# A change to a kernel

A Trainium2 kernel in raw Bass. Each change is traced through the code before it is run; then its result is given, and at the end why.

## The inputs

From the reference program:

~~~python
D_MODEL = 1024
BATCH = 1
SEQ = 256
DEPTH = 2
HEAD_DIM = 64
MIX_HALF = D_MODEL // 2
SGU_GROUPS = 4
SGU_WIDTH = MIX_HALF
SGU_GROUP_DIM = SGU_WIDTH // SGU_GROUPS
CHUNK = 128
DIFF_HEADS = MIX_HALF // (2 * HEAD_DIM)
DIFF_QK = DIFF_HEADS * 2 * HEAD_DIM
DIFF_V = DIFF_HEADS * 2 * HEAD_DIM
Q_BLOCK = 128
DIL_PAIRS = ((128, 1), (512, 4), (2048, 16))
DIL_GROUPS = len(DIL_PAIRS)
DIL_HEADS = MIX_HALF // HEAD_DIM
DIL_WIDTH = DIL_HEADS * HEAD_DIM
WIN_BLOCK = 128
CONV_WIDTH = MIX_HALF
CONV_K = 31
EVEN_IN = 2 * SGU_WIDTH + 2 * DIFF_QK + DIFF_V
ODD_IN = 2 * DIL_GROUPS * DIL_WIDTH + DIL_WIDTH + 2 * CONV_WIDTH
MIX_OUT = SGU_WIDTH + DIFF_V
N_EVEN = (DEPTH + 1) // 2
N_ODD = DEPTH // 2
N_EXPERTS = 16
N_EXPERT_GROUPS = 4
EXPERTS_PER_GROUP = N_EXPERTS // N_EXPERT_GROUPS
TOP_K = 2
EXPERT_FF = D_MODEL // 2
RMS_EPS = 1e-6
LN_EPS = 1e-5
kernel_name = 'hybrid_sgu_diffattn_dilated_conformer_moe'
~~~

The reference program's inputs, by name, type and shape:

~~~text
x: float32 [1, 256, 1024]
c: float32 [1, 1024]
norm1_g: float32 [2, 1024]
norm2_g: float32 [2, 1024]
ada_w: float32 [2, 1024, 6144]
ada_b: float32 [2, 6144]
ev_w_in: float32 [1, 1024, 2560]
ev_w_out: float32 [1, 1024, 1024]
sgu_ln_g: float32 [1, 512]
sgu_ln_b: float32 [1, 512]
sgu_w: float32 [1, 4, 128, 128]
sgu_b: float32 [1, 4, 128]
lam_q1: float32 [1, 64]
lam_k1: float32 [1, 64]
lam_q2: float32 [1, 64]
lam_k2: float32 [1, 64]
diff_subln_g: float32 [1, 128]
od_w_in: float32 [1, 1024, 4608]
od_w_out: float32 [1, 1024, 1024]
conv_w: float32 [1, 31, 512]
conv_b: float32 [1, 512]
conv_ln_g: float32 [1, 512]
conv_ln_b: float32 [1, 512]
router_w: float32 [1024, 16]
router_b: float32 [16]
moe_w_gu: float32 [2, 16, 1024, 1024]
moe_w_down: float32 [2, 16, 512, 1024]
final_g: float32 [1024]
~~~

## The kernel

This version passes the check below. Parts that the changes do not touch are left out, as marked.

~~~python
from contextlib import ExitStack
import concourse.bass as bass
from concourse import mybir
ALU = mybir.AluOpType
ACT = mybir.ActivationFunctionType
AX = mybir.AxisListType.X
F32 = mybir.dt.float32
F32R = mybir.dt.float32r
I32 = mybir.dt.int32
P = 128
D = 1024
KC = D // P
T = 2
PANELS = 7
POS = 16
SLOTS = 64
W = 512
# ... lines 18 to 21 left out
C_C, C_NG, C_ADAB, C_CONVB, C_CLG, C_CLB = 0, 8, 40, 136, 140, 144
C_CONVW = 148
C_SGUB = C_CONVW + 4 * TAPS
C_RW = C_SGUB + 4
C_ALL = C_RW + KC * 16
# ... lines 27 to 32 left out
DENSE = 10
# ... lines 34 to 104 left out
        self.slot = at % PANELS
        self.before = at // PANELS
        self.landed = 16 * (self.before + 1)
        self.done = self.before + 1
def pre_place(l, item):
    return Place(PRE_AT[l] + PRE[l].index(item))
# ... lines 111 to 114 left out
def body_place(l, item):
    return Place(BODY_AT[l] + BODY[l].index(item))
# ... lines 117 to 123 left out
NORM_ROOT = [1, 6, 7, 9, 10]
ATT_PE = ["S0 F T0 S2 T1 A0 A1 F T2 S4 T3 A2 A3 F T4 F T5 F A4 A5".split(),
# ... lines 126 to 132 stand in the diff
        h0 = 4 * j if t == 0 else 2 * (j - 2)
        return t, slice(h0, h0 + nh), nh, nk
# ... lines 135 to 138 left out
def trunk(nc, x, cols, rows, router_b, ada_w, ev_w_in, ev_w_out, sgu_w, od_w_in, od_w_out, w_gu, w_down,
          final_g, out):
    ctx = ExitStack()
    with ctx:
        def sb(name, shape, dt=F32):
            return ctx.enter_context(nc.sbuf_tensor(name, shape, dt))
        def sem(name):
            return ctx.enter_context(nc.semaphore(name))
        ring = sb("ring", [P, PANELS, KC * W])
        xs = sb("xs", [P, T, D])
        xh = sb("xh", [P, T, D])
        with nc.sbuf_tensor("hT_r", [P, KC * T * P], F32R) as hT_r:
            pass
        hT = sb("hT", [P, KC, T * P])
        gb = sb("gb", [P, 2, D])
        col = sb("col", [P, C_ALL])
        ident = sb("ident", [P, P])
        ones = sb("ones", [P, P])
# ... lines 157 to 161 left out
        HEAD, TAIL = 7168, 5632
# ... lines 163 to 165 left out
        mod = sb("mod", [P, 2, 48])
        modp = sb("modp", [P, 2, 16])
        table = sb("table", [P, 344])
        order = sb("order", [P, 16], I32)
        rb_row = sb("rb_row", [P, 16])
        with nc.sbuf_tensor("tail", [P, TAIL], F32) as tail:
            pass
        bank = [ctx.enter_context(nc.psum_tensor(f"bank{b}", [P, 512], F32)) for b in range(8)]
# ... lines 174 to 176 left out
        def view(off, *dims, base=scr):
            n = 1
            for d in dims:
                n *= d
            if base is scr and off >= HEAD:
                base, off = tail, off - HEAD
            v = base[:, off:off + n]
            if len(dims) == 2:
                v = v.rearrange("p (a b) -> p a b", a=dims[0])
            if len(dims) == 3:
                v = v.rearrange("p (a b c) -> p a b c", a=dims[0], b=dims[1])
            if len(dims) == 4:
                v = v.rearrange("p (a b c d) -> p a b c d", a=dims[0], b=dims[1], c=dims[2])
            return v
        sm = lambda off, *dims: view(off, *dims, base=small)
        cact = sm(0, 8)
        ssq, rms_t, rstd = sm(8, 2), sm(10, 2), sm(12, 2)
        shift = lambda l, s, c: mod[:, l, 24 * s + c:24 * s + c + 1]
        scale = lambda l, s, c: mod[:, l, 24 * s + 8 + c:24 * s + 9 + c]
        xshift = lambda l, c: modp[:, l, c:c + 1]
        xscale = lambda l, c: modp[:, l, 8 + c:9 + c]
        def fours(a):
            return a.rearrange("p (q c) -> p c q", c=4)
        def chunks4(a):
            return a.rearrange("p (c q) -> p c q", c=4)
# ... lines 202 to 219 left out
        lg = sm(424, 2, 16)
# ... lines 221 to 232 left out
        one2 = [sm(720 + 2 * k, 2) for k in range(6)]
# ... lines 234 to 247 left out
        qz = [view(0, 4, 256), view(3072, 4, 256)]
        wT, sgw = view(1024, 4, 128), view(3072, 4, 128)
# ... lines 250 to 256 stand in the diff
        glu = view(5120, 4, 286)
        conv = view(7168, 4, 256)
# ... lines 259 to 266 left out
        hT_all = hT[:, :, :].rearrange("p c n -> p (c n)")
        x_hi, x_lo = sb("x_hi", [P, T, D], F32R), sb("x_lo", [P, T, D], F32R)
# ... lines 269 to 286 left out
        room = view(181, 16, base=table)
        rover = view(197, 2, 16, base=table)
# ... lines 289 to 294 stand in the diff
        fgrow = gb[:, 0, :]
        front_done, half_in = sem("front_done"), sem("half_in")
        front_in = [sem("front_in0"), sem("front_in1")]
        panel_in = [sem(f"panel_in{s}") for s in range(PANELS)]
        panel_done = [sem(f"panel_done{s}") for s in range(PANELS)]
# ... lines 300 to 305 left out
        modp_full, modp_out = sem("modp_full"), sem("modp_out")
        acc_out, row_sum, rows_added = (sem(n) for n in ("acc_out", "row_sum", "rows_added"))
        late_out = sem("late_out")
        router_part, router_out, pick_step = (sem(n) for n in ("router_part", "router_out", "pick_step"))
        quarter, xh_dve = sem("quarter"), sem("xh_dve")
        part_ready, acc_ready, half_ready = (sem(n) for n in ("part_ready", "acc_ready", "half_ready"))
        ada_step = sem("ada_step")
        dve_step = sem("dve_step")
# ... lines 314 to 319 stand in the diff
        fill_dve = [sem("fill_dve0"), sem("fill_dve1")]
# ... lines 321 to 328 left out
        class_full, class_out, v_turned, merged, og_turned, out_half = (sem(n) for n in (
# ... lines 330 to 339 left out
        hi_ready, lo_ready = sem("hi_ready"), sem("lo_ready")
# ... lines 341 to 368 left out
        def emptied(l, f):
            mine = FILLS[l][f][1] in DVE_EMPTIES[l]
            n = sum((FILLS[l][g][1] in DVE_EMPTIES[l]) == mine for g in range(f + 1))
            return (fill_dve if mine else fill_act)[l], n
        def wait_fill(eng, l, f):
            pl = pre_place(l, FILLS[l][f][:2])
# ... lines 375 to 380 stand in the diff
            def load(pl, dst, src, wait):
                if wait:
                    sp.wait_ge(panel_done[pl.slot], pl.before)
                sp.dma_start(dst, src).then_inc(panel_in[pl.slot], 16)
# ... lines 385 to 404 left out
            def load_body(l):
                e = {k: k for k in range(NATURAL)}
                for at, (kind, k) in enumerate(BODY[l]):
                    if at == FRONT_AT[l]:
                        sp.wait_ge(turn_free, FRONT_FREE[l])
                        load_front(l, 0, 0)
                    if l == 1 and at == MERGED_AT:
                        sp.wait_ge(merged, 1)
                        for r in range(4):
                            for t in range(T):
# ... lines 415 to 422 stand in the diff
                        load_front(l, 1, e[NATURAL])
                    pl = body_place(l, (kind, k))
# ... lines 425 to 427 left out
                    if k not in e:
                        if k == NATURAL:
                            sp.wait_ge(order_ready, l + 1)
# ... lines 431 to 466 left out
        def _(pool):
# ... lines 468 to 479 left out
            for v in range(8):
                pool.memset(nslope[:, 0, v:v + 1], -(2.0 ** (-2 * (v // 2 + 1))))
                last = pool.memset(nslope[:, 1, v:v + 1], -(2.0 ** -(v + 1)))
# ... lines 483 to 490 left out
            pool.iota(idx, [[-1, 2 * P]], base=P + 256, channel_multiplier=1).then_inc(dist_i, 1)
# ... lines 492 to 497 left out
            pool.affine_select(out=dist[:, 1, :], in_=dist[:, 0, :], compare_op=ALU.is_ge, fill=BIG, base=0,
                               pattern=[[1, 2 * P]], channel_multiplier=-1).then_inc(dist_i, 1)
# ... lines 500 to 505 stand in the diff
                pool.tensor_tensor(to, of, minus_half.to_broadcast([P, of.shape[1]]), ALU.pow).then_inc(pow_done, 1)
            root(0)
# ... lines 508 to 517 left out
            pool.tensor_tensor(router_pick, ident[:, 0:16], ident[:, 32:48], ALU.add).then_inc(pick_step, 1)
            pool.wait_ge(pick_step, 1)
# ... lines 520 to 527 stand in the diff
        @block.tensor
        def _(pe):
            turn, misc = Turn(), Turn()
            def take(which):
                sems = turn_free if which is turn else misc_free
                if which.n:
                    pe.wait_ge(sems, which.value())
            def give(which, ins):
                ins.then_inc(turn_full if which is turn else misc_full, 1)
                which.tick()
            def transposes(blocks, which=None, rows_=P):
                which = which or turn
                b = bank[6] if which is turn else bank[7]
                take(which)
                for k, src in enumerate(blocks):
# ... lines 543 to 577 stand in the diff
                for _ in range(n):
                    pe.matmul(b[:, :], ident[:, :], ident[:, :].unsqueeze(1).to_broadcast([P, 4, P]),
                              start=True, stop=True)
            def ada_sum(acc, pl):
                take(misc)
                pe.wait_ge(panel_done[pl.slot], pl.done)
                ins = column_sums(bank[7], 0, acc, ones[:, 0:1])
                give(misc, ins)
            def column_sums(b, at, acc, one):
                for m in range(4):
                    for g in range(0, P, 32):
# ... lines 589 to 614 stand in the diff
                ins.then_inc(row_sum, 1)
# ... lines 616 to 639 left out
            def fill(l, f, cs=None):
# ... lines 641 to 645 left out
                cs = cs or range(4 * (f % 2), 4 * (f % 2) + 4)
                if f >= 4 and cs[0] == 0:
                    pe.wait_ge(*emptied(l, f - 4))
                    pe.wait_ge(*emptied(l, f - 3))
                x_part, w = (mixT if kind == "out" else hT), panel(pl.slot)
                if f % 2 == 0:
                    pe.wait_ge(panel_in[pl.slot], pl.landed)
                for c in cs:
                    if p == 0 and l == 0 and c < 4:
                        pe.wait_ge(hT_dve, c + 1)
# ... lines 656 to 665 stand in the diff
                                            start=(c == 0), stop=(c == KC - 1), skip_group_check=True)
# ... lines 667 to 671 left out
                if cs[-1] == KC - 1:
                    ins.then_inc(panel_done[pl.slot], 1)
            def attention(l, g, between):
                base = DENSE * l
# ... lines 676 to 770 left out
            def conv_part(j, *cs):
                pl, f = pre_place(1, ("out", j)), 18 + 2 * j
                w = panel(pl.slot)
                if cs[0] == 4:
# ... lines 775 to 778 left out
                    pe.wait_ge(panel_in[pl.slot], pl.landed)
# ... lines 780 to 783 left out
            def attended_T(t):
                pe.wait_ge(cout_ready, t + 1)
# ... lines 786 to 800 stand in the diff
                def late_rows(*js):
# ... lines 802 to 824 left out
                def out_part(j, t, *cs):
                    pl = pre_place(0, ("out", j))
                    pe.wait_ge(panel_in[pl.slot], pl.landed)
                    made = aout_ready if cs[0] < 4 else bout_ready
                    pe.wait_ge(turn_free, mixed[t, made])
                    if cs[0] == 4:
                        pe.wait_ge(*emptied(0, 6 + 2 * j + t))
                        if j == 0:
                            pe.wait_ge(late_out, t + 1)
                    for c in cs:
                        ins = pe.matmul(fill_bank(10 + 2 * j + t, 0)[:, :], mixT[:, c, t * P:(t + 1) * P],
                                        panel(pl.slot)[:, c, :], start=(c == 4), stop=(c == 3), skip_group_check=True)
                    if c == 3:
                        ins.then_inc(*((panel_done[pl.slot], 1) if t else (out_half, 1)))
# ... lines 839 to 867 left out
                out_part(0, 1, 4, 5, 6, 7)
# ... lines 869 to 876 stand in the diff
# ... lines 877 to 929 left out
                pe.wait_ge(*emptied(1, 17))
# ... lines 931 to 964 stand in the diff
                pe.matmul(bank[7][:, 16:32], tri[:, :], oh1[:, 1, :], start=False, stop=True)
                pe.matmul(bank[7][:, 32:48], ones[:, :], oh1[:, 0, :], start=True, stop=False)
# ... lines 967 to 974 stand in the diff
            def gather(b, ccs, slots, w):
                for c, cc in enumerate(ccs):
# ... lines 977 to 982 left out
            def gate_up(b, h, ws, first, last):
                r, done = SLOTS // len(ws), []
# ... lines 985 to 1021 left out
            def experts(l):
# ... lines 1023 to 1068 left out
                def result(b):
# ... lines 1070 to 1078 left out
                    done = down(to, actT[b % 2], ws, ccs)
# ... lines 1080 to 1098 left out
                def residual_in(k):
# ... lines 1100 to 1107 stand in the diff
                        over = pe.value_load(flag[0:1, l:l + 1])
# ... lines 1109 to 1161 left out
            for n in (0, 1):
                ada_row(n)
                keep_busy(1)
# ... lines 1165 to 1177 stand in the diff
        @block.scalar
        def _(act):
            turn = Turn()
            def turn_copy(dst, n):
                act.wait_ge(turn_full, turn.value(1))
                turn.tick()
                act.activation(dst, n, ACT.Copy).then_inc(turn_free, 1)
            def square(ph, k):
                t, j = (k % 2, k // 2) if ph % 2 else (k // 2, k % 2)
                to = view(2048 + W * k, W) if ph % 2 else xh[:, t, j * W:(j + 1) * W]
                of = xs[:, t, j * W:(j + 1) * W] if ph in (0, 1, 3) else bank[4 + k][:, :]
                return act.activation(to, of, ACT.Square, accum_out=ssq4[:, t, j:j + 1])
# ... lines 1190 to 1229 stand in the diff
                t, hs, nh, nk = att_fill(l, j)
# ... lines 1231 to 1236 left out
            def attention(l, g, between):
                base = DENSE * l
# ... lines 1239 to 1335 left out
            def odd():
# ... lines 1337 to 1356 left out
                for c in range(4):
                    act.activation(mixT[:, 4 + c, :], conv[:, c, :], ACT.Silu, scale=col[:, C_CLG + c:C_CLG + c + 1],
                                   bias=col[:, C_CLB + c:C_CLB + c + 1]).then_inc(dout_ready, 1)
# ... lines 1360 to 1364 left out
            def row_out(n):
                l, a = ROUTE_ROWS[n]
                pl = body_place(l, ("A", a))
# ... lines 1368 to 1380 stand in the diff
                    act.wait_ge(*((h_full, h_at(l, "H", g, n)) if k == 2 else (t_full, t_at(l, "H", g, n))))
                    w = width(g)
                    for c, cc in enumerate(chunks(g, n)):
                        ins = act.activation(hg_of[g][:, cc, 0:w], bank[k][:, c * w:(c + 1) * w], ACT.Identity,
                                             scale=xscale(l, cc), bias=xshift(l, cc))
                    ins.then_inc(y_free if k == 2 else t_free, 1)
                def turn_out(kind, n, dst, w):
                    act.wait_ge(t_full, t_at(l, kind, n))
                    act.activation(dst.rearrange("p a b -> p (a b)")[:, 0:w], bank[3][:, 0:w], ACT.Copy).then_inc(t_free, 1)
# ... lines 1390 to 1427 left out
            act.dma_start(xs[:, :, :], x.rearrange("(t p) d -> p t d", p=P)).then_inc(x_in, 16)
            act.wait_ge(cols_in, 16)
            act.wait_ge(consts, 4)
            act.activation(cact, col[:, C_C:C_C + 8], ACT.Silu).then_inc(cact_ready, 1)
            squares(0)
            for l in range(2):
                norm(2 * l)
# ... lines 1435 to 1444 stand in the diff
                overflow(l)
            act.wait_ge(pow_done, NORM_ROOT[4])
            act.wait_ge(fg_half, 1)
            act.activation(xh[:, 0, 0:W], xh[:, 0, 0:W], ACT.Copy, scale=rstd[:, 0:1]).then_inc(final_half, 1)
            act.wait_ge(final_half, 1)
            for t in range(T):
                act.wait_ge(final_ready, t + 1)
                act.dma_start(out[t * P:(t + 1) * P, :], xh[:, t, :]).then_inc(out_sem, 16)
            act.wait_ge(out_sem, 32)
        @block.vector
        def _(dve):
            misc = Turn()
            steps = [0]
            def step(ins):
                steps[0] += 1
                ins.then_inc(dve_step, 1)
                dve.wait_ge(dve_step, steps[0])
            def misc_in():
                dve.wait_ge(misc_full, misc.value(1))
                misc.tick()
# ... lines 1465 to 1503 left out
            def open_phase(ph):
                scale_up(ph // 2, ph % 2, range(8)).then_inc(x_ready, 1)
# ... lines 1506 to 1529 left out
            def rstd_of(ph):
                dve.wait_ge(ssq_ready, ph + 1)
                step(dve.tensor_tensor(ssq, ssq4[:, :, 0], ssq4[:, :, 1], ALU.add))
                dve.tensor_scalar(rms_t, ssq, 1.0 / D, RMS_EPS, ALU.mult, ALU.add).then_inc(pow_asked, 1)
            def tile_1(ph):
                dve.wait_ge(pow_done, NORM_ROOT[ph])
                for j in range(2):
# ... lines 1537 to 1565 stand in the diff
                if n >= 2 and (l == 0 or n >= 8):
# ... lines 1567 to 1674 left out
            def residual(l, f, k):
                j, t = k // 2, k % 2
                if t == 0:
                    dve.wait_ge(out_half, 2 * l + j + 1)
# ... lines 1679 to 1690 stand in the diff
                    o = R_LAM + 128 * k
                    step(dve.tensor_tensor(lam_p[:, k, :], row[:, o:o + 64], row[:, o + 64:o + 128], ALU.mult))
                dve.tensor_reduce(lam_t[:, 0:2], lam_p, AX, ALU.add).then_inc(lam_part, 1)
# ... lines 1694 to 1747 left out
                gates_out(0, (1,))
# ... lines 1749 to 1755 stand in the diff
                ada_acc(acc_odd[0], pre_place(1, ("ada", 4)))
                ada_acc(acc_odd[1], pre_place(1, ("ada", 5)))
# ... lines 1758 to 1838 left out
                dense_scores(5)
# ... lines 1840 to 1847 stand in the diff
                    ins = dve.scalar_tensor_tensor(out=tmp[:, t, :], in0=vals[:, t, :], scalar=one[:, t:t + 1],
                                                   in1=rev16[:, 0:width], op0=ALU.is_ge, op1=ALU.mult)
# ... lines 1850 to 1859 stand in the diff
                step(dve.reciprocal(one2[0], one2[0]))
# ... lines 1861 to 1865 left out
                dve.tensor_tensor(pair_sum, q4[:, :, :, 0], q4[:, :, :, 1], ALU.add).then_inc(misc_free, 1)
# ... lines 1867 to 1888 left out
# ... lines 1889 to 1906 stand in the diff
                step(dve.tensor_tensor(rg[:, 2:4, :], gates, one2[3].unsqueeze(2).to_broadcast([P, 2, 16]), ALU.mult))
                dve.tensor_copy(rg[:, 5, :], bank[7][:, 32:48]).then_inc(misc_free, 1)
                dve.wait_ge(misc_free, misc.n)
                dve.tensor_copy(rg[:, 4, :], no16)
# ... lines 1911 to 1916 stand in the diff
                step(dve.tensor_tensor(chosen, fuller.unsqueeze(1).to_broadcast([P, SORTED, SORTED]),
# ... lines 1918 to 1962 left out
                def activation(b):
                    dve.wait_ge(sil_ready, nth(l, b))
                    dve.tensor_tensor(act_t[b % 2], bank[b % 2][:, 256:512], sil[b % 2], ALU.mult).then_inc(act_ready, 1)
# ... lines 1966 to 2072 left out
            scale_up(0, 0, range(4, 8)).then_inc(x_ready, 1)
            dve.wait_ge(turn_full, 1)
# ... lines 2075 to 2082 stand in the diff
            over = experts(0)
            dve.wait_ge(tail_free, 3)
            overflow(0, over)
            tail_rstd(2)
# ... lines 2087 to 2094 stand in the diff
            overflow(1, over)
            tail_rstd(4)
            dve.wait_ge(fg_in, 16)
            dve.tensor_tensor(xh[:, 0, 0:W], bank[4][:, :], fgrow[:, 0:W], ALU.mult).then_inc(fg_half, 1)
            dve.wait_ge(pow_done, NORM_ROOT[4])
# ... lines 2100 to 2135 left out
~~~

## The check

Each version is built for the chip and then run in the instruction-level simulator with its race detector on. The run must end, and the outputs must be finite and agree with the reference within bounds. A version can fail by a data race, a semaphore race, a deadlock, NaN or inf, wrong values, a read of memory that it has not written, or a refusal by the build. The simulator fills memory that was never written with NaN and refuses most reads of bytes that still belong to an earlier tile.

## Change 1, to the kernel above

~~~diff
--- before.py
+++ after.py
@@ -126,7 +126,7 @@
           "S0 F T0 S2 F T1 A0 A1 F T2 S4 T3 A2 A3 F T4 F T5 A4 A5 F".split()]
 ATT_ACT = ["S0 S1 F T0 T1 S2 S3 F T2 T3 S4 S5 F T4 F T5 F".split(),
            "S0 S1 F T0 T1 S2 S3 T2 T3 F S4 S5 F T4 T5".split()]
-QUARTERS = [[0, 1, 2, 3], [0, 2, 1, 3]]
+QUARTERS = range(4)
 def att_fill(l, j):
     nh, nk, t = (4, P, 0) if j < 2 else (2, 2 * P, 1)
     if l == 0:
@@ -250,7 +250,7 @@
         acc_even = [gb[:, 1, 0:W], gb[:, 1, W:2 * W]]
         acc_odd = [gb[:, 0, 0:W], gb[:, 0, W:2 * W]]
         acc_experts = acc_odd + [gb[:, 1, W:2 * W], view(512, W)]
-        ROW_BANK = [bank[b] for b in (4, 5, 7, 4, 4, 5)]
+        ROW_BANK = [bank[b] for b in (4, 5, 4, 5, 4, 5)]
         def acc_of(j):
             return (acc_even if j // 2 % 2 == 0 else acc_odd)[j % 2]
         sg = gb[:, 1, :].rearrange("p (c n) -> p c n", c=4)
@@ -289,6 +289,9 @@
         target = view(229, SORTED, base=table)
         router_pick = view(272, 16, base=table)
         router_sum = view(0, 2 * P)
+        router_w, router_shift = view(0, P, base=table), view(P, 16, base=table)
+        router_row = view(P + 16, 16, base=table)
+        shifted = sm(762, 8, 16)
         key, fuller = view(243, SORTED, base=table), view(257, SORTED, base=table)
         below, chosen = view(1536, SORTED, SORTED, base=hT_all), view(1732, SORTED, SORTED, base=hT_all)
         picked = view(0, 5, SORTED, SORTED, base=hT_all)
@@ -314,6 +317,8 @@
         x_ready, ssq_ready, pow_done, xh_ready, xT_ready = (sem(n) for n in (
             "x_ready", "ssq_ready", "pow_done", "xh_ready", "xT_ready"))
         hT_dve, hT_act = sem("hT_dve"), sem("hT_act")
+        x_turned, turned_act, turned_dve = sem("x_turned"), sem("turned_act"), sem("turned_dve")
+        router_made, lo_pool, normed = sem("router_made"), sem("lo_pool"), sem("normed")
         turn_full, turn_free = sem("turn_full"), sem("turn_free")
         misc_full, misc_free = sem("misc_full"), sem("misc_free")
         fill_act = [sem("fill_act0"), sem("fill_act1")]
@@ -375,6 +380,8 @@
             eng.wait_ge(panel_done[pl.slot], pl.done)
         def fill_bank(f, l=1):
             return bank[f % 4] if l else bank[4 + f] if f < 2 else bank[(f - 2) % 4]
+        def quarter_bank(l, k):
+            return fill_bank((18 if l else 10) + k, l)
         block = ctx.enter_context(nc.Block())
         @block.sync
         def _(sp):
@@ -415,8 +422,10 @@
                                 o = 64 * (r % 2) + 32 * t
                                 sp.dma_start(og_token[r::4, t, :], og_class[o:o + 32, r // 2, :]).then_inc(og_turned, 16)
                     if (kind, k) == ("X", NATURAL):
-                        sp.wait_ge(lo_ready, 4 * (l + 1))
-                        sp.wait_ge(row_sum, 4 + 2 * l)
+                        last = pre_place(l, ("out", 1))
+                        sp.wait_ge(panel_done[last.slot], last.done)
+                        sp.wait_ge(ssq_ready, 2 * l + 2)
+                        sp.wait_ge(row_sum, 2 + 4 * l)
                         load_front(l, 1, 1)
                     if (kind, k) == ("D", NATURAL):
                         sp.wait_ge(front_done, 3 * l + 2)
@@ -500,6 +509,16 @@
             roots = [(rstd, rms_t), (mv[:, 2:3], mv[:, 3:4]), (mv[:, 2:3], mv[:, 3:4]),
                      (ms4[:, 4:8], ms4[:, 0:4]), (ms4[:, 4:8], ms4[:, 0:4]), (rstd, rms_t), (rstd, rms_t),
                      (mv[:, 2:4], mv[:, 0:2]), (rstd, rms_t), (rstd, rms_t)]
+            def low_parts(l):
+                pool.wait_ge(router_part, 2 * l + 2)
+                pool.wait_ge(pow_done, NORM_ROOT[2 * l + 1])
+                for h in range(2):
+                    o = slice(h * W, (h + 1) * W)
+                    pool.tensor_scalar(hT_all[:, o], xs[:, 0, o], rstd[:, 0:1], None, ALU.mult).then_inc(normed, 1)
+                    pool.wait_ge(normed, 2 * l + h + 1)
+                    pool.wait_ge(hi_ready, 4 * l + 2 * h + 1)
+                    pool.tensor_tensor(chunks4(x_lo[:, 0, o]), fours(hT_all[:, o]), chunks4(x_hi[:, 0, o].bitcast(F32)),
+                                       ALU.subtract).then_inc(lo_pool, 1)
             def root(n):
                 to, of = roots[n]
                 pool.wait_ge(pow_asked, n + 1)
@@ -520,8 +539,11 @@
             pool.tensor_tensor(router_pick, router_pick, ident[:, 64:80], ALU.add).then_inc(pick_step, 1)
             pool.wait_ge(pick_step, 2)
             pool.tensor_tensor(router_pick, router_pick, ident[:, 112:128], ALU.add).then_inc(pick_step, 1)
-            for n in range(5, 9):
+            root(5)
+            low_parts(0)
+            for n in range(6, 9):
                 root(n)
+            low_parts(1)
             pool.wait_ge(front_done, 6)
             pool.dma_start(fgrow, final_g.partition_broadcast(P)).then_inc(fg_in, 16)
             root(9)
@@ -543,35 +565,46 @@
                     ins = pe.transpose(b[:, k * P:(k + 1) * P], src, ident[:, :])
                 give(which, ins)
             def norm_T(ph):
-                if ph == 1:
-                    next_row(0)
-                    next_row(1)
-                if ph == 3:
-                    next_row(4)
-                    next_row(5)
-                    keep_busy(2, bank[6])
                 for b in range(4):
                     if b % 2 == 0:
-                        pe.wait_ge(xh_ready, 2 * ph + b // 2 + 1)
-                        pe.wait_ge(xh_dve, 2 * ph + b // 2 + 1)
+                        pe.wait_ge(xh_ready, ph + b // 2 + 1)
+                        pe.wait_ge(xh_dve, ph + b // 2 + 1)
                     for k in range(4):
                         c, t = 2 * b + k // 2, k % 2
                         ins = pe.transpose(bank[b][:, k * P:(k + 1) * P], xh[:, t, c * P:(c + 1) * P], ident[:, :])
                     ins.then_inc(xT_ready, 1)
-                if ph == 3:
-                    keep_busy(1, bank[6])
-                if ph == 1:
-                    next_row(2)
-                if ph % 2 == 1:
-                    pe.wait_ge(hT_dve, 4 * (ph + 1))
-                    pe.wait_ge(hT_act, 4 * (ph + 1))
+            def turn_quarter(l, k):
+                j, t = k // 2, k % 2
+                pe.wait_ge(quarter, 4 * l + k + 1)
+                for i in range(4):
+                    c = 4 * j + i
+                    b = quarter_bank(l, 0 if k == 3 and i >= 2 else k)
+                    ins = pe.transpose(b[:, i * P:(i + 1) * P], xs[:, t, c * P:(c + 1) * P], ident[:, :])
+                ins.then_inc(x_turned, 1)
+            def route_quarter(l, k):
+                j, t = k // 2, k % 2
+                if k == 0:
+                    pe.wait_ge(router_made, 2 * l + 1)
+                    pe.wait_ge(turn_free, turn.n)
+                pe.wait_ge(turned_act, 4 * l + k + 1)
+                if k == 3:
+                    pe.wait_ge(turned_dve, l + 1)
+                for i in range(4):
+                    c, o = 4 * j + i, 16 * (4 * j + i - (i == 3))
+                    ins = pe.matmul(bank[6][32 * i:32 * i + 32, t * P:(t + 1) * P], router_w[:, o:o + 32],
+                                    hT[:, c, t * P:(t + 1) * P], start=(j == 0), stop=(j == 1), skip_group_check=True)
+                if j:
+                    ins.then_inc(router_part, 1)
+            def shift_row(l):
+                take(misc)
+                pe.wait_ge(router_made, 2 * l + 2)
+                give(misc, pe.matmul(bank[7][:, 0:16], ones[:, :], router_shift, start=True, stop=True))
             def mod_by_fours(ph):
                 l = ph // 2
                 pe.wait_ge(x_ready, ph + 1)
-                pe.wait_ge(acc_out, 2 + 4 * l)
                 for a in range(4):
                     for c in range(4):
-                        ins = pe.matmul(bank[5][32 * a:32 * a + 32, 256 + c:272:4], ident[:, c::4],
+                        ins = pe.matmul(quarter_bank(l, 1)[32 * a:32 * a + 32, c:16:4], ident[:, c::4],
                                         mod[:, l, 24 + a:40:4], start=True, stop=True, skip_group_check=True)
                 ins.then_inc(modp_full, 1)
             def keep_busy(n, b=bank[5]):
@@ -589,26 +622,26 @@
                         ins = pe.matmul(b[g:g + 32, at + m:at + m + 1], acc[:, m * P + g:m * P + g + 32], one,
                                         start=True, stop=True, skip_group_check=True)
                 return ins
-            def row_products(b, pl):
-                pe.wait_ge(panel_in[pl.slot], pl.landed)
-                for c in range(KC):
+            def row_products(b, pl, cs=range(KC)):
+                if cs[0] == 0:
+                    pe.wait_ge(panel_in[pl.slot], pl.landed)
+                for c in cs:
                     g = 32 * (c % 4)
                     ins = pe.matmul(b[g:g + 32, :], cact[:, c:c + 1].to_broadcast([P, 32]), panel(pl.slot)[:, c, :],
                                     start=(c < 4), stop=(c >= 4), skip_group_check=True)
-                ins.then_inc(panel_done[pl.slot], 1)
+                if cs[-1] == KC - 1:
+                    ins.then_inc(panel_done[pl.slot], 1)
             def ada_row(n):
                 if n:
                     pe.wait_ge(acc_ready, n)
                 if n == 3:
                     keep_busy(1, bank[6])
                 row_products(bank[6], pre_place(0, ("ada", FIRST_ADA[n])))
-            def next_row(n):
-                if n == 2:
-                    pe.wait_ge(misc_free, misc.n)
-                if n >= 3:
-                    pe.wait_ge(acc_out, 1 if n == 3 else 4)
+            def next_row(n, cs=range(KC)):
+                if n in (2, 3):
+                    pe.wait_ge(acc_out, n - 1)
                 l, a = ROUTE_ROWS[n]
-                row_products(ROW_BANK[n], body_place(l, ("A", a)))
+                row_products(ROW_BANK[n], body_place(l, ("A", a)), cs)
             def next_row_sum(n):
                 pe.wait_ge(acc_out, n + 1)
                 ins = column_sums(bank[6], 4 * (n % 4), acc_experts[n % 4], thirty_second)
@@ -656,10 +689,10 @@
                     if p == 0 and l == 0 and c >= 4:
                         pe.wait_ge(hT_act, c - 3)
                     if p == 0 and l == 1 and c == 0:
-                        pe.wait_ge(hT_dve, 10)
-                        pe.wait_ge(hT_act, 10)
+                        pe.wait_ge(hT_dve, 6)
+                        pe.wait_ge(hT_act, 6)
                     if p == 0 and l == 1 and c >= 4:
-                        pe.wait_ge(hT_act if c // 2 % 2 else hT_dve, 8 + 2 * (c // 4) + c % 2 + 1)
+                        pe.wait_ge(hT_act if c // 2 % 2 else hT_dve, 4 + 2 * (c // 4) + c % 2 + 1)
                     for h in range(2):
                         if tokens:
                             ins = pe.matmul(banks[h][:, :], x_part[:, c, h * P:(h + 1) * P], w[:, c, :],
@@ -786,15 +819,16 @@
                 transposes([qT[1].rearrange("p a b -> p (a b)")[:, t * 512 + c * P:t * 512 + (c + 1) * P]
                             for c in range(4)])
                 at_turn["out"] = at_turn.get("out", turn.n)
-            def out_rows(j, t):
+            def out_rows(j, t, cs=range(4)):
                 pl = pre_place(1, ("out", j))
                 w = panel(pl.slot)
-                if t == 0 and j == 0:
-                    pe.wait_ge(turn_free, at_turn["out"])
-                for c in range(4):
+                if j == 0 and cs[0] == 0:
+                    pe.wait_ge(turn_free, turn.n if t else at_turn["out"])
+                for c in cs:
                     ins = pe.matmul(fill_bank(18 + 2 * j + t)[:, :], mixT[:, c, t * P:(t + 1) * P], w[:, c, :],
                                     start=False, stop=(c == 3), skip_group_check=True)
-                ins.then_inc(*((panel_done[pl.slot], 1) if t else (out_half, 1)))
+                if cs[-1] == 3:
+                    ins.then_inc(*((panel_done[pl.slot], 1) if t else (out_half, 1)))
             def even():
                 base = 0
                 ada = lambda j: ada_sum(acc_of(j), pre_place(0, ("ada", j)))
@@ -869,8 +903,12 @@
                 gate_rows(0, 0, (1,))
                 out_part(0, 1, 0, 1, 2, 3)
                 gate_row2(0)
-                for t in range(T):
-                    out_part(1, t, 4, 5, 6, 7, 0, 1, 2, 3)
+                turn_quarter(0, 0)
+                out_part(1, 0, 4, 5, 6, 7, 0, 1, 2, 3)
+                turn_quarter(0, 1)
+                route_quarter(0, 0)
+                shift_row(0)
+                out_part(1, 1, 4, 5, 6, 7, 0, 1, 2, 3)
             def odd():
                 for f in range(10):
                     fill(1, f)
@@ -931,34 +969,42 @@
                 pe.wait_ge(class_out, 2)
                 attention(1, 0, [[F(0, 4, 5)], [F(0, 6)], [F(0, 7)], [F(1, 4), lambda: attended_T(0), F(1, 5)],
                                  [F(1, 6)], [F(1, 7)]])
-                out_rows(0, 0)
+                out_rows(0, 0, (0, 1))
                 attended_T(1)
+                out_rows(0, 0, (2, 3))
+                out_rows(0, 1)
+                turn_quarter(1, 0)
                 out_rows(1, 0)
-                pe.wait_ge(turn_free, turn.n)
-                for j in range(2):
-                    out_rows(j, 1)
+                turn_quarter(1, 1)
+                route_quarter(1, 0)
+                shift_row(1)
+                out_rows(1, 1)
             def route(l):
-                for c in range(KC):
-                    g, o = 32 * (c % 4), C_RW + 16 * (c - (c % 4 == 3))
-                    ins = pe.matmul(bank[6][g:g + 32, 0:2 * P], col[:, o:o + 32], hT[:, c, :], start=(c < 4), stop=(c >= 4),
-                                    skip_group_check=True)
-                ins.then_inc(router_part, 1)
+                first = 4 * l
+                turn_quarter(l, 2)
+                route_quarter(l, 1)
+                next_row(first, range(4))
+                turn_quarter(l, 3)
+                route_quarter(l, 2)
+                route_quarter(l, 3)
                 take(misc)
                 pe.wait_ge(pick_step, 3)
-                keep_busy(1, bank[0])
-                pe.wait_ge(acc_out, 3)
-                pe.wait_ge(router_out, l + 1)
                 for t in range(T):
+                    pe.wait_ge(router_out, 2 * l + t + 1)
                     ins = pe.matmul(bank[7][:, t * 16:(t + 1) * 16], router_sum[:, t * P:(t + 1) * P], router_pick,
                                     start=True, stop=True)
                 give(misc, ins)
+                next_row(first, range(4, KC))
+                next_row(first + 1)
                 mod_by_fours(2 * l + 1)
                 if l == 0:
-                    next_row(3)
-                for n in range(4 * l, 3 + 3 * l):
-                    next_row_sum(n)
-                    keep_busy(l, bank[0])
-                keep_busy(2, bank[0])
+                    next_row(2)
+                    next_row_sum(0)
+                    next_row_sum(1)
+                else:
+                    next_row_sum(4)
+                    next_row_sum(5)
+                    keep_busy(3, bank[0])
                 pe.wait_ge(oh_ready, l + 1)
                 pe.matmul(bank[7][:, 0:16], tri[:, :], oh1[:, 0, :], start=True, stop=True)
                 pe.matmul(bank[7][:, 16:32], ones[:, :], oh1[:, 0, :], start=True, stop=False)
@@ -967,8 +1013,7 @@
                 ins = pe.matmul(bank[7][:, 32:48], ones[:, :], oh1[:, 1, :], start=False, stop=True)
                 give(misc, ins)
                 if l == 0:
-                    keep_busy(1, bank[0])
-                    next_row_sum(3)
+                    next_row(3)
                 else:
                     pe.wait_ge(rows_added, 2)
                     gate_row2(1)
@@ -1100,8 +1145,12 @@
                     pe.matmul(bank[4 + k][:, :], ident[:, :], xs[:, k // 2, (k % 2) * W:(k % 2) * W + W],
                               start=False, stop=False, skip_group_check=True)
                 for g, n, k in FIRST_ROWS:
-                    pe.wait_ge(lo_ready, 4 * l + 2 * n + 2)
+                    pe.wait_ge(lo_ready, 2 * l + n + 1)
+                    pe.wait_ge(lo_pool, 2 * l + n + 1)
                     rows(g, n, k)
+                if l == 0:
+                    next_row_sum(2)
+                    next_row_sum(3)
                 for b in range(BLOCKS):
                     if b == BLOCKS - 3:
                         pe.wait_ge(flag_ready, l + 1)
@@ -1165,13 +1214,11 @@
                 ada_row_sum(n)
             keep_busy(1)
             even()
-            norm_T(1)
             route(0)
             over = experts(0)
             overflow(0, over)
             norm_T(2)
             odd()
-            norm_T(3)
             route(1)
             over = experts(1)
             overflow(1, over)
@@ -1190,40 +1237,44 @@
             def squares(ph):
                 if ph == 0:
                     act.wait_ge(x_in, 16)
-                for n, k in enumerate(QUARTERS[ph // 2] if ph % 2 else range(4)):
-                    if ph % 2:
-                        act.wait_ge(quarter, 4 * (ph // 2) + n + 1)
+                for k in QUARTERS:
                     ins = square(ph, k)
                 ins.then_inc(ssq_ready, 1)
+            def quarters(l):
+                for k in QUARTERS:
+                    j, t = k // 2, k % 2
+                    act.wait_ge(quarter, 4 * l + k + 1)
+                    ins = square(2 * l + 1, k)
+                    if k == 3:
+                        ins.then_inc(ssq_ready, 1)
+                    n = 4 if k < 3 else 2
+                    act.wait_ge(x_turned, 4 * l + k + 1)
+                    act.activation(hT[:, 4 * j:4 * j + n, t * P:(t + 1) * P],
+                                   quarter_bank(l, k)[:, 0:n * P].rearrange("p (c n) -> p c n", c=n), ACT.Copy)\
+                       .then_inc(turned_act, 1)
             def tail_squares(l):
                 for k in (0, 1, 3):
                     act.wait_ge(tail_full, 4 * l + k + 1)
                     square(2 * l + 2, k).then_inc(*((ssq_ready, 1) if k == 3 else (tail_free, 1)))
             def high_part(t, h):
-                act.activation(chunks4(x_hi[:, t, h * W:(h + 1) * W]), fours(xh[:, t, h * W:(h + 1) * W]), ACT.Copy)\
-                   .then_inc(hi_ready, 1)
-            def norm(ph):
+                act.activation(chunks4(x_hi[:, t, h * W:(h + 1) * W]), fours(xs[:, t, h * W:(h + 1) * W]), ACT.Copy,
+                               scale=rstd[:, t:t + 1]).then_inc(hi_ready, 1)
+            def rows_0(ph):
                 act.wait_ge(pow_done, NORM_ROOT[ph])
                 for j in range(2):
                     of = bank[4 + j][:, :] if ph == 2 else xs[:, 0, j * W:(j + 1) * W]
                     act.activation(xh[:, 0, j * W:(j + 1) * W], of, ACT.Copy, scale=rstd[:, 0:1]).then_inc(xh_ready, 1)
-                l, s = ph // 2, ph % 2
+            def norm(ph):
+                rows_0(ph)
+                l = ph // 2
                 act.wait_ge(x_ready, ph + 1)
                 for c in ((2, 3, 6, 7) if ph else range(4, 8)):
-                    act.wait_ge(xT_ready, 4 * ph + c // 2 + 1)
+                    act.wait_ge(xT_ready, 2 * ph + c // 2 + 1)
                     act.activation(hT[:, c, :], bank[c // 2][:, 256 * (c % 2):256 * (c % 2) + 256], ACT.Identity,
-                                   scale=scale(l, s, c), bias=shift(l, s, c)).then_inc(hT_act, 1)
+                                   scale=scale(l, 0, c), bias=shift(l, 0, c)).then_inc(hT_act, 1)
                 if ph == 2:
                     for j in range(2):
                         act.activation(xs[:, 0, j * W:(j + 1) * W], bank[4 + j][:, :], ACT.Copy).then_inc(xs_back, 1)
-                if s == 1:
-                    act.wait_ge(xh_ready, 2 * ph + 2)
-                    high_part(0, 0)
-                    if l == 0:
-                        row_out(2)
-                    act.wait_ge(router_part, l + 1)
-                    act.activation(router_sum, bank[6][:, 0:2 * P], ACT.Copy).then_inc(router_out, 1)
-                    high_part(0, 1)
             def mixed_T(c0, t):
                 turn_copy(mixT[:, c0:c0 + 4, t * P:(t + 1) * P], bank[6][:, :].rearrange("p (c n) -> p c n", c=4))
             def exps(l, n, j, s_, nm, den):
@@ -1368,13 +1419,22 @@
                 act.wait_ge(panel_done[pl.slot], pl.done)
                 act.activation(acc_experts[n % 4], ROW_BANK[n][:, :], ACT.Copy).then_inc(acc_out, 1)
             def route(l):
+                for t in range(T):
+                    act.wait_ge(router_part, 2 * l + t + 1)
+                    act.activation(router_sum[:, t * P:(t + 1) * P], bank[6][:, t * P:(t + 1) * P], ACT.Copy)\
+                       .then_inc(router_out, 1)
+                act.wait_ge(pow_done, NORM_ROOT[2 * l + 1])
+                high_part(0, 0)
                 act.wait_ge(lgm_ready, l + 1)
                 act.activation(pr, lg, ACT.Exp).then_inc(pr_ready, 1)
+                high_part(1, 0)
+                row_out(4 * l)
+                high_part(0, 1)
+                row_out(4 * l + 1)
+                high_part(1, 1)
                 if l == 0:
+                    row_out(2)
                     row_out(3)
-                act.wait_ge(xh_dve, 4 * l + 4)
-                for h in range(2):
-                    high_part(1, h)
                 act.wait_ge(modp_out, l + 1)
             def experts(l):
                 def rows_in_place(g, n, k):
@@ -1435,10 +1495,7 @@
                 if l == 0:
                     turn_copy(wT, bank[6][:, :].rearrange("p (c n) -> p c n", c=4))
                 even() if l == 0 else odd()
-                squares(2 * l + 1)
-                row_out(4 * l)
-                row_out(4 * l + 1)
-                norm(2 * l + 1)
+                quarters(l)
                 route(l)
                 experts(l)
                 tail_squares(l)
@@ -1537,29 +1594,40 @@
                     of = bank[6 + j][:, :] if ph == 2 else xs[:, 1, j * W:(j + 1) * W]
                     dve.tensor_scalar(xh[:, 1, j * W:(j + 1) * W], of, rstd[:, 1:2], None, ALU.mult).then_inc(xh_dve, 1)
             def hT_rows(ph):
-                l, s = ph // 2, ph % 2
+                l = ph // 2
                 for c in ((0, 1, 4, 5) if ph else range(4)):
-                    dve.wait_ge(xT_ready, 4 * ph + c // 2 + 1)
+                    dve.wait_ge(xT_ready, 2 * ph + c // 2 + 1)
                     dve.tensor_scalar(hT[:, c, :], bank[c // 2][:, 256 * (c % 2):256 * (c % 2) + 256],
-                                      scale(l, s, c), shift(l, s, c),
+                                      scale(l, 0, c), shift(l, 0, c),
                                       ALU.mult, ALU.add).then_inc(hT_dve, 1)
-            def low_part(l, t, h):
-                dve.wait_ge(hi_ready, 4 * l + 2 * t + h + 1)
+            def router_weights(l):
+                open_phase(2 * l + 1)
+                dve.wait_ge(x_ready, 2 * l + 2)
+                w = col[:, C_RW:C_RW + P].rearrange("p (c e) -> p c e", c=KC)
+                sc_, sh_ = (mod[:, l, o:o + 8].unsqueeze(2).to_broadcast([P, KC, 16]) for o in (32, 24))
+                dve.tensor_tensor(router_w.rearrange("p (c e) -> p c e", c=KC), w, sc_, ALU.mult).then_inc(router_made, 1)
+                step(dve.tensor_tensor(shifted, w, sh_, ALU.mult))
+                dve.tensor_reduce(router_shift, shifted.rearrange("p c e -> p e c"), AX, ALU.add).then_inc(router_made, 1)
+            def shift_row_out():
+                misc_in()
+                dve.tensor_copy(router_row, bank[7][:, 0:16]).then_inc(misc_free, 1)
+            def last_quarter_turned(l):
+                dve.wait_ge(x_turned, 4 * l + 4)
+                dve.tensor_copy(hT[:, 6:8, P:2 * P], quarter_bank(l, 0)[:, 2 * P:4 * P].rearrange("p (c n) -> p c n", c=2))\
+                   .then_inc(turned_dve, 1)
+            def low_part(l, h):
+                dve.wait_ge(hi_ready, 4 * l + 2 * h + 2)
                 o = slice(h * W, (h + 1) * W)
-                dve.tensor_tensor(chunks4(x_lo[:, t, o]), fours(xh[:, t, o]), chunks4(x_hi[:, t, o].bitcast(F32)),
-                                  ALU.subtract).then_inc(lo_ready, 1)
+                dve.scalar_tensor_tensor(out=chunks4(x_lo[:, 1, o]), in0=fours(xs[:, 1, o]), scalar=rstd[:, 1:2],
+                                         in1=chunks4(x_hi[:, 1, o].bitcast(F32)), op0=ALU.mult, op1=ALU.subtract)\
+                   .then_inc(lo_ready, 1)
             def norm(ph):
-                l, s = ph // 2, ph % 2
-                if s:
-                    rstd_of(ph)
                 tile_1(ph)
                 dve.wait_ge(x_ready, ph + 1)
                 hT_rows(ph)
                 if ph == 2:
                     for j in range(2):
                         dve.tensor_copy(xs[:, 1, j * W:(j + 1) * W], bank[6 + j][:, :]).then_inc(xs_back, 1)
-                if s == 1:
-                    low_part(l, 0, 0)
             def scores(l, n, j, s_, nm, d):
                 t, hs, nh, nk = att_fill(l, j)
                 dve.wait_ge(score_done, n + 1 if l else n + 2 - n % 2)
@@ -1679,12 +1747,12 @@
                 else:
                     wait_fill(dve, l, f + k)
                 tmp = view((9728 if l else 8192) + 512 * (k % 2), 512)
-                sem_, n = emptied(l, f + QUARTERS[l].index(k))
+                sem_, n = emptied(l, f + k)
                 dve.tensor_tensor(tmp, fill_bank(f + k, l)[:, :], gb[:, 0, j * W:(j + 1) * W], ALU.mult).then_inc(sem_, 1)
                 dve.wait_ge(sem_, n)
                 xx = xs[:, t, j * W:(j + 1) * W]
                 dve.tensor_tensor(xx, xx, tmp, ALU.add).then_inc(quarter, 1)
-                dve.wait_ge(quarter, 4 * l + QUARTERS[l].index(k) + 1)
+                dve.wait_ge(quarter, 4 * l + k + 1)
             def even():
                 dve.wait_ge(rows_in, 16)
                 for k in range(2):
@@ -1749,7 +1817,9 @@
                 residual(0, 10, 0)
                 residual(0, 10, 1)
                 gate_row2_out(0)
+                router_weights(0)
                 residual(0, 10, 2)
+                shift_row_out()
                 residual(0, 10, 3)
             def odd():
                 step(dve.memset(glu[:, :, 0:TAPS - 1], 0.0))
@@ -1840,8 +1910,12 @@
                 token_weights(1)
                 token_out(1)
                 dve.wait_ge(xs_back, 4)
-                for k in QUARTERS[1]:
-                    residual(1, 18, k)
+                residual(1, 18, 0)
+                router_weights(1)
+                residual(1, 18, 1)
+                residual(1, 18, 2)
+                shift_row_out()
+                residual(1, 18, 3)
             def first_place(vals, width, one, tmp):
                 step(dve.tensor_reduce(one, vals, AX, ALU.max))
                 for t in range(T):
@@ -1850,10 +1924,16 @@
                 step(ins)
                 step(dve.tensor_reduce(one, tmp, AX, ALU.max))
             def route(l):
+                last_quarter_turned(l)
+                rstd_of(2 * l + 1)
                 misc_in()
-                logits = bank[7][:, 0:32].rearrange("p (t e) -> p t e", t=2)
-                step(dve.tensor_reduce(one2[0], logits, AX, ALU.max))
-                dve.tensor_tensor(lg, logits, one2[0].unsqueeze(2).to_broadcast([P, 2, 16]), ALU.subtract)\
+                dve.wait_ge(pow_done, NORM_ROOT[2 * l + 1])
+                for t in range(T):
+                    ins = dve.scalar_tensor_tensor(out=lg[:, t, :], in0=bank[7][:, t * 16:(t + 1) * 16],
+                                                   scalar=rstd[:, t:t + 1], in1=router_row, op0=ALU.mult, op1=ALU.add)
+                step(ins)
+                step(dve.tensor_reduce(one2[0], lg, AX, ALU.max))
+                dve.tensor_tensor(lg, lg, one2[0].unsqueeze(2).to_broadcast([P, 2, 16]), ALU.subtract)\
                    .then_inc(lgm_ready, 1)
                 dve.wait_ge(pr_ready, l + 1)
                 step(dve.tensor_reduce(one2[0], pr, AX, ALU.add))
@@ -1889,18 +1969,17 @@
                 ins.then_inc(oh_ready, 1)
                 dve.wait_ge(oh_ready, l + 1)
                 dve.wait_ge(modp_full, l + 1)
-                dve.tensor_copy(modp[:, l, :], bank[5][:, 256:272]).then_inc(modp_out, 1)
+                dve.tensor_copy(modp[:, l, :], quarter_bank(l, 1)[:, 0:16]).then_inc(modp_out, 1)
                 if l == 1:
                     dve.wait_ge(row_sum, 6)
                     dve.tensor_tensor(mod[:, 1, 40:48], bank[6][:, 0:8], col[:, C_ADAB + 88:C_ADAB + 96], ALU.add)\
                        .then_inc(rows_added, 1)
-                low_part(l, 1, 0)
+                low_part(l, 0)
                 misc_in()
                 step(dve.scalar_tensor_tensor(out=rg[:, 0:2, :], in0=bank[7][:, 0:32].rearrange("p (t e) -> p t e", t=2),
                                               scalar=1.0, in1=oh1, op0=ALU.add, op1=ALU.mult))
                 slot_map(pcur[0], rg, 0)
-                for t in range(T):
-                    low_part(l, t, 1)
+                low_part(l, 1)
                 step(dve.tensor_tensor(gates, pr, oh1, ALU.mult))
                 step(dve.tensor_reduce(one2[3], gates, AX, ALU.add))
                 step(dve.reciprocal(one2[3], one2[3]))
@@ -1911,6 +1990,7 @@
                 dve.tensor_copy(rgs[:, 0:4, 2:NATURAL], rg[:, 0:4, 2:NATURAL])
                 step(dve.scalar_tensor_tensor(out=key, in0=rg[:, 5, NATURAL:16], scalar=16.0, in1=no16[:, NATURAL:16],
                                               op0=ALU.mult, op1=ALU.add))
+                dve.wait_ge(lo_pool, 2 * l + 2)
                 step(dve.tensor_tensor(below, key.unsqueeze(1).to_broadcast([P, SORTED, SORTED]),
                                        key.unsqueeze(2).to_broadcast([P, SORTED, SORTED]), ALU.is_lt))
                 step(dve.tensor_reduce(fuller, below, AX, ALU.add))
@@ -2075,8 +2155,6 @@
             dve.wait_ge(dist_i, 2)
             distances()
             even()
-            open_phase(1)
-            norm(1)
             dve.wait_ge(rb_in, 16)
             dve.wait_ge(slots_ready, 7)
             route(0)
@@ -2087,8 +2165,6 @@
             open_phase(2)
             norm(2)
             odd()
-            open_phase(3)
-            norm(3)
             route(1)
             over = experts(1)
             dve.wait_ge(tail_free, 6)
~~~

### Trace

1. Hunks in order.
 - `QUARTERS` becomes `range(4)` for both layers.
 - `ROW_BANK` becomes banks 4,5,4,5,4,5.
 - New views: `router_w`, `router_shift` and `router_row` in `table` columns 0:160, and `shifted` in `small`.
 - New semaphores: `x_turned`, `turned_act`, `turned_dve`, `router_made`, `lo_pool`, `normed`. New helper `quarter_bank`.
 - SP: waits before `load_front(l, 1, 1)`.
 - Pool: `low_parts` writes `hT_all[:, 0:1024]` and `x_lo` tile 0.
 - PE: `norm_T` serves only phases 0 and 2. `turn_quarter`, `route_quarter` (bank 6) and `shift_row` (bank 7) are new. `mod_by_fours` moves to `quarter_bank(l, 1)`. `row_products` and `out_rows` can be split. `even`, `odd`, `route` and the start of `experts` are reordered.
 - ACT: `quarters` replaces `squares` for odd phases; `high_part` reads `xs`; `route` is reordered.
 - DVE: `router_weights`, `shift_row_out`, `last_quarter_turned`, `low_part`, and logits scaled by `rstd`.

2. Quarter order and banks. Layer 0 has `fill_bank(10 + k, 0)`, so `quarter_bank(0, k)` is bank k. Layer 1 has `bank[(18 + k) % 4]`, giving banks 2,3,0,1. Could a transpose overwrite an unread output? `turn_quarter` waits `quarter, 4 * l + k + 1`, raised by the add that follows the bank's evacuation (`dve.wait_ge(sem_, n)`). For k=3, i=2,3, the target is columns 256:512 of quarter 0's bank. `route_quarter(l, 0)` has already waited `turned_act, 4 * l + 1`, so ACT has read that bank. Closed.

3. Phase counts after the odd phases stop using `xh`. `xh_ready` gets 2 at phase 0 and 2 at phase 2; `norm_T(2)` waits 3 and 4. `xT_ready` gets 4 and 4; phase 2 waits `2 * ph + c // 2 + 1` = 5..8. `hT_dve` is 4 after phase 0; `fill` at c=0 waits 6, and c=4 waits 4+2+0+1=7. `x_ready` reaches 2 in `router_weights(0)`, 3 in `open_phase(2)`, 4 in `router_weights(1)`. All agree.

4. Could layer 0 deadlock around `shift_row`? PE: `turn_quarter(0,0)` (quarter 1), `out_part(1, 0)`, `turn_quarter(0,1)` (quarter 2), `route_quarter(0,0)` (`router_made` 1, `turned_act` 1), `shift_row` (`router_made` 2), `out_part(1, 1)`. DVE: residuals 0 and 1, `gate_row2_out`, `router_weights` (`router_made` 1, 2), residual 2 (`out_half` 2 from `out_part(1, 0)`), `shift_row_out`, residual 3 (panel of `out_part(1, 1)`). Each wait has an earlier producer. Layer 1: `out_rows(0, 0)` gives `out_half` 3, `out_rows(0, 1)` frees residual 1, `out_rows(1, 0)` gives `out_half` 4, and `router_made` goes to 3 and 4. No cycle.

5. Router accumulation in bank 6. The lines are `pe.matmul(bank[6][32 * i:32 * i + 32, t * P:(t + 1) * P], ... start=(j == 0), stop=(j == 1), skip_group_check=True)` with `j, t = k // 2, k % 2`.
 - k=0: j=0, t=0, columns 0:128, start True on i=0..3, i.e. on quadrants 0..3.
 - k=1: j=0, t=1, columns 128:256, start True on the same four quadrants.
 - k=2: j=1, t=0, columns 0:128, start False.
 - k=3: j=1, t=1, columns 128:256, start False.

6. Do the two column halves disturb each other? Both lie in bytes 0:1024 of bank 6, on the same partitions. The PSUM page of the Trainium skill states that a starting matmul clears the written-bits over the whole 2 KiB bank for the quadrants it writes, whichever columns it writes, and that a later non-starting matmul overwrites where the bit is clear. After k=0, bits of columns 0:128 are set. k=1 with start True clears them in each quadrant and sets only 128:256. k=2 then finds 0:128 clear and overwrites. The partial sums from chunks 0..3 of tile 0 are lost. k=3 finds 128:256 set, because k=2 carries no start, and adds correctly.

7. Could something restore those bits or fold in the lost half? Between k=1 and k=2, PE issues `next_row(first, range(4))` into bank 4 and `turn_quarter(l, 3)` into quarter banks; none is bank 6. `take(misc)` comes later. The old code avoided this: one matmul covered `bank[6][g:g + 32, 0:2 * P]`, so each quadrant had a single start (c<4) followed by c>=4. `skip_group_check=True` removes the group check, and no error is raised on PSUM for this.

8. Consequence. ACT copies `bank[6][:, t * P:(t + 1) * P]` to `router_sum`. The pick matmul sums four quadrants, so tile 0's logits carry only chunks 4..7 of eight. DVE scales them by `rstd` and adds `router_row`. For 128 of 256 tokens, half the contraction is missing, so `pr` and the chosen experts change. The values stay finite. Both layers do this.

9. Low parts. `hi_ready` order is (0,0),(1,0),(0,1),(1,1). Pool waits `4*l + 2*h + 1` for tile 0 and DVE waits `4*l + 2*h + 2` for tile 1: matching. Pool overwrites `hT_all` only after `router_part, 2 * l + 2`, raised by the k=2 and k=3 products, so the router's reads are over. DVE's `below` waits `lo_pool, 2 * l + 2`. Closed.

10. Row sums. `next_row(2)` waits `acc_out` 1 before reusing bank 4, and `next_row(3)` waits 2 for bank 5. `next_row_sum(0)` writes bank 6 only after `router_out, 2 * l + 2` was met. The DVE reader of sums 0..3 in layer 0, the bytes `load_front` writes, and other uses of `table` columns 0:160 are in left-out lines, so those orders cannot be judged.

11. `mod_by_fours` now writes `quarter_bank(l, 1)`: bank 1, then bank 3. Its earlier content was read by ACT before `turned_act, 4 * l + 2`, which `route_quarter(l, 1)` waits on. DVE reads it after `modp_full`. PE's first gathers wait `lo_ready`, raised by DVE after that copy. No fault is visible there.

12. Weighing. Semaphore counts, bank evacuation and the printed queue orders close. The certain fault is step 6: the start on token tile 1 clears the bits of tile 0 in the same bank and quadrants, so tile 0's first half is overwritten on every schedule. The hidden placement of `table` views is a lesser, unproved risk. The forecast is a run that ends with finite but wrong outputs, from misrouted tokens of tile 0.

Verdict before the run: it gives wrong values (chance of passing: 14 in 100).

### Result

The version failed with a data race.

~~~text
PsumBankConflict: PSUM bank conflict (core 0): PE WRITE(bank6) and the earlier Activation READ(bank6) both use PSUM bank 6, partitions 0-31, and nothing orders them: the earlier instruction is Activation instruction #69 and engine PE is only synchronized with Activation instructions through #68.
Prior Instruction I-5050 : ACT Activation wait:S[router_part]>=1 out=[dt.float32@scr_set:[[7168, 128], [1, 128]]] in=[dt.float32@bank6_set:[[512, 128], [1, 128]], 0, 1, 0] func=ActivationFunctionType.Copy  update:S[router_out]++1
Current Instruction I-1852 :  PE Matmult wait:S[turned_dve]>=1 out=[dt.float32@bank6_set+128:[[512, 32], [1, 128]]] in=[dt.float32@hT_set+1152:[[2048, 128], [1, 128]], dt.float32@table_set+64:[[344, 128], [1, 32]]] start_tensor_calc=False stop_tensor_calc=True tile_size=(128, 32) tile_position=(0, 0) 
~~~

## Trying a fix

The message names two accesses to bank 6, partitions 0-31. ACT's read, I-5050, covers columns 0:128 after `router_part` reaches 1: the first copy in `route`. PE's write, I-1852, starts at column 128, reads `hT` at 1152 (chunk 4, tile 1) and weights at 64: `route_quarter(0, 3)`, i=0. PE raises `router_part` after quarter 2, then issues quarter 3, which waits for `turned_act` and `turned_dve` but not for that copy. Disjoint columns still share bank and quadrant. The change's per-tile wait `2 * l + t + 1` set it off; ACT must wait for both tiles, since PE needs no copy before quarter 3.

Step 6's separate fault stands: quarter 1's start clears quarter 0's written-bits. Only quarter 0 may start; its clear covers the whole bank, so quarter 1 overwrites.

~~~diff
--- before.py
+++ after.py
@@ -593,5 +593,5 @@
                     c, o = 4 * j + i, 16 * (4 * j + i - (i == 3))
                     ins = pe.matmul(bank[6][32 * i:32 * i + 32, t * P:(t + 1) * P], router_w[:, o:o + 32],
-                                    hT[:, c, t * P:(t + 1) * P], start=(j == 0), stop=(j == 1), skip_group_check=True)
+                                    hT[:, c, t * P:(t + 1) * P], start=(k == 0), stop=(j == 1), skip_group_check=True)
                 if j:
                     ins.then_inc(router_part, 1)
@@ -1420,6 +1420,6 @@
                 act.activation(acc_experts[n % 4], ROW_BANK[n][:, :], ACT.Copy).then_inc(acc_out, 1)
             def route(l):
+                act.wait_ge(router_part, 2 * l + 2)
                 for t in range(T):
-                    act.wait_ge(router_part, 2 * l + t + 1)
                     act.activation(router_sum[:, t * P:(t + 1) * P], bank[6][:, t * P:(t + 1) * P], ACT.Copy)\
                        .then_inc(router_out, 1)
~~~

Both copies now follow quarter 3 in either layer. No cycle arises: PE reaches the second `router_part` without waiting for `router_out`, and ACT finishes `quarters` first. With one start per quadrant, quarter 1 overwrites cleared columns and quarters 2 and 3 add. No printed write enters bank 6 between quarters 0 and 3. The remaining risk is a fault the race hid: `table` columns 0:160, or left-out readers of the moved row sums. A pass is more likely than not. Chance of passing: 71 in 100.

The patched version passed the check.

The pass confirms that the patch cures the race: both copies now follow quarter 3, and the overlap of tile 0's copy with that quarter is given up. The patched version was not run on a chip. "ACT must wait for both tiles" is too strong: a PE wait for `router_out` at `2 * l + 1` before quarter 3 would also order them. No run tested the `start=(k == 0)` hunk alone.

## Why change 1 failed

The deciding rule is in the message and the PSUM page of the Trainium skill: a conflict goes by bank and 32-partition quadrant, so disjoint columns do not help. Before the change, `route` on PE raised `router_part` once, after its last product, so ACT's copy of the bank followed every write of the sum.

If the two accesses overlap on a chip, that page gives a collision error, and the copy mostly reads wrong data.

The trace in hindsight. Step 8 quoted ACT's copy `bank[6][:, t * P:(t + 1) * P]` and step 10 checked `next_row_sum(0)` against `router_out`, but no step set the t=0 copy against k=3's write. Step 12's claim that bank evacuation closes was therefore false: the increment under `if j:` fires at k=2 as well as k=3, and no `router_out` wait stands between the two calls. That was readable before the run.

The lost-bits fault of steps 5 to 8 follows from the rule that step 6 states, but the version was stopped by the race and the result shows no output values, so that run neither confirms nor denies it. The patched version does not have it, since only k=0 starts. Its pass does not show what the old starts would have given, because both hunks ran together. Step 12 ranked this fault first without asking whether another check would stop the run earlier. Its forecast of a run that ends was false: the race stopped the run.

To carry over. When the work in one PSUM bank is split into column ranges with a separate increment for each, check every access that another engine makes after an increment against the reader which that increment releases, by bank and quadrant. Check too whether a later range's start clears the written-bits of a range that still has products to add.
